# A change to a kernel

A Trainium2 kernel in raw Bass. Each change is traced through the code before it is run; then its result is given, and at the end why.

## The inputs

From the reference program:

~~~python
D_MODEL = 1024
BATCH = 1
SEQ = 1024
DEPTH = 2
N_MIXERS = 2
N_ATTN_LAYERS = (DEPTH + 1) // 2
N_POOL_LAYERS = DEPTH // 2
N_HEADS = 8
HEAD_DIM = D_MODEL // (2 * N_HEADS)
V_DIM = 2 * HEAD_DIM
QK_WIDTH = 2 * N_HEADS * HEAD_DIM
ROT_DIM = HEAD_DIM // 4
ROPE_THETA = 500000.0
Q_BLOCK = 128
SUBLN_EPS = 1e-5
POOL_WINDOWS = (2, 4, 8, 16)
N_POOL_GROUPS = len(POOL_WINDOWS)
POOL_GROUP_DIM = D_MODEL // N_POOL_GROUPS
N_GROUPS = 4
EXPERTS_PER_GROUP = 8
N_EXPERTS = N_GROUPS * EXPERTS_PER_GROUP
TOP_K = 2
D_EXPERT = D_MODEL // 2
MOE_BLOCK = 128
ROUTER_BIAS_SCALE = 0.01
DEEPNORM_ALPHA = (2 * DEPTH) ** 0.25
DEEPNORM_BETA = (8 * DEPTH) ** -0.25
LN_EPS = 1e-5
CHUNK = 64
EPS = 1e-6
ROPE_THETA_2 = 10000.0
RET_HEADS = 4
RET_HEAD_DIM = 64
RET_WIDTH = RET_HEADS * RET_HEAD_DIM
MLA_HEADS = 8
MLA_NOPE = 64
MLA_ROPE = 32
MLA_V = 64
MLA_WIDTH = MLA_HEADS * MLA_V
MLA_Q_RANK = 256
MLA_KV_RANK = 128
GLA_HEADS = 4
GLA_DK = 32
GLA_DV = 64
GLA_KWIDTH = GLA_HEADS * GLA_DK
def setup_inputs(seed=0):
    out = dict(first_inputs(seed))
    for name, value in second_inputs(seed + 1).items():
        if name != "x":
            out[name + "_2"] = value
    return out
def setup_inputs(seed=0):
    import zlib
    import numpy as np
    out = dict(_drawn_inputs(seed))
    spreads = {}
    factors = {'attn_lk1': 3.566,
     'attn_lq2': 4.2,
     'attn_sub_g': 4.379,
     'pool_scale': 6.112,
     'moe_b_grp_router': 6.973,
     'moe_b_exp_router': 5.045,
     'norm_w_2': 6.9,
     'ada_b_2': 2.87,
     'mla_q_norm_2': 8.0,
     'w_uq_2': 2.723,
     'mla_kv_norm_2': 8.0,
     'gla_b_g2_2': 8.0,
     'gla_norm_2': 8.0,
     'final_norm_2': 2.874}
    for name, (base, spread) in spreads.items():
        noise = np.random.default_rng([zlib.crc32(name.encode()), seed]).standard_normal(out[name].shape)
        drawn = base * np.exp(spread * noise) if base else spread * noise
        out[name] = jnp.asarray(drawn.astype(out[name].dtype))
    for name, factor in factors.items():
        out[name] = (out[name] * factor).astype(out[name].dtype)
    return out
~~~

## The kernel

This version passes the check below. Parts that the changes do not touch are left out, as marked.

~~~python
import math
from contextlib import ExitStack
import numpy as np
import concourse.bass as bass
from concourse import mybir
F32 = mybir.dt.float32
F32R = mybir.dt.float32r
I32 = mybir.dt.int32
F16 = mybir.dt.float16
ALU = mybir.AluOpType
ACT = mybir.ActivationFunctionType
AX = mybir.AxisListType
# ... lines 13 to 16 left out
KC = D // P
HALF = 512
HEADS = 8
HD = 64
VD = 2 * HD
QKV = 3 * D
ROT = HD // 4
LAMBDA_INIT = 0.8 - 0.6 * math.exp(0.0)
ALPHA = 4 ** 0.25
LN_EPS = 1e-5
RMS_EPS = 1e-6
NEG = -1.0e30
NOWHERE = 65536.0
GROUPS, PER_GROUP = 4, 8
EXPERTS = GROUPS * PER_GROUP
DE = D // 2
OVER = 2 * SEQ // P
BLOCKS = EXPERTS + OVER
BCOLS = BLOCKS + 2
POOL_WINDOWS = (2, 4, 8, 16)
PG = D // len(POOL_WINDOWS)
RH, RD = 4, 64
MH, NOPE, ROPE_D, MV = 8, 64, 32, 64
MQ = NOPE + ROPE_D
MQR, MKVR = 256, 128
GH, GDK, GDV, GRANK = 4, 32, 64, 16
CH = 64
COLS = {}
_at = 0
for _n, _w in (("rq", 256), ("rk", 256), ("rv", 256), ("rz", 256), ("mq", 256), ("mkv", 128), ("mkr", 32),
               ("mz", 512), ("gq", 128), ("gk", 128), ("gv", 256), ("gg", 16), ("gz", 256)):
    COLS[_n] = (_at, _at + _w)
    _at += _w
IN_COLS = _at
NCHUNK = 6
CW = IN_COLS // NCHUNK
def constant_parts():
    p = np.arange(P)[:, None]
    c = np.arange(P)[None, :]
    f = np.float32
    parts = {
        "ident": (p == c).astype(f),
        "causal": np.where(c > p, f(NEG), f(0)),
        "chunked": np.where((c >= CH) & (p < CH), f(NEG), f(0)),
        "before": (p < c).astype(f),
        "iota": np.broadcast_to(np.arange(P, dtype=f), (P, P)),
        "token": (p + P * np.arange(TILES)[None, :]).astype(f),
    }
    inv = f(500000.0) ** (-np.arange(0, ROT, 2, dtype=f) / f(ROT))
    ang = np.arange(SEQ, dtype=f)[:, None] * inv[None, :].astype(f)
    for name, t in (("rcos", np.cos(ang)), ("rsin", np.sin(ang))):
        parts[name] = t.astype(f).reshape(TILES, P, ROT // 2).transpose(1, 0, 2).reshape(P, -1)
    parts["inv"] = np.broadcast_to(f(10000.0) ** (-np.arange(RD // 2, dtype=f) / f(RD // 2)), (P, RD // 2))
    lg = np.log1p(-np.exp2(-5.0 - np.arange(RH, dtype=f))).astype(np.float64)
    j, i = np.arange(P)[:, None, None] % CH, np.arange(CH)[None, None, :]
    scale = RD ** -0.5
    parts["decay"] = (np.exp(lg[None, :, None] * np.abs(i - j)) * scale).reshape(P, -1)
    head = 2 * np.arange(2)[None, :, None] + (np.arange(P) // RD)[:, None, None]
    parts["rqw"] = np.exp(lg[head] * (np.arange(P)[None, None, :] % CH + 1.0)).reshape(P, -1)
    parts["rkw"] = np.exp(lg[None, :] * (CH - 1.0 - np.arange(P)[:, None] % CH)) * scale
    parts["ra"] = np.exp(CH * lg[head[:, :, 0]])
    parts["ghead"] = (p // GDK == np.arange(GH)[None, :]).astype(f)
    parts["scan"] = np.broadcast_to((np.arange(P) % CH != 0).astype(f), (P, P))
    parts["past"] = (np.arange(CH)[None, :] >= p % CH).astype(f)
    return {n: np.ascontiguousarray(a, dtype=f) for n, a in parts.items()}
def inverse_counts():
    t = np.arange(SEQ)
    return np.stack([1.0 / np.minimum(t + 1, w) for w in POOL_WINDOWS]).astype(np.float32).reshape(1, -1)
LINE, STEP, ROW = 64, 32, 2048
FIRST = 16512
FILLED = [0]
def lined(nc, stack, name, shape, dt=F32, wide=False):
    def take(label, size, *form):
        FILLED[0] += size
        t = stack.enter_context(nc.sbuf_tensor(label, *form))
        stack.callback(lambda: FILLED.__setitem__(0, FILLED[0] - size))
        return t
    size = -(-4 * math.prod(shape[1:]) // STEP) * STEP
    line = ROW if dt == F32R and size >= ROW and wide else LINE
    gap = -(FILLED[0] + FIRST) % line
# ... lines 97 to 102 stand in the diff
    def __enter__(self):
        self.stack = ExitStack()
        self.sems = []
        return self
    def sb(self, name, shape, dt=F32):
        return lined(self.nc, self.stack, f"{self.name}_{name}", shape, dt, self.name[:3] in ("qkv", "exp"))
# ... lines 109 to 122 stand in the diff
    def __call__(self, ins):
        self.n += 1
        ins.then_inc(self.sem, 1)
        return ins
    def wait(self):
        self.eng.wait_ge(self.sem, self.base + self.n)
def rows(ap, i):
    return ap[i * P:(i + 1) * P, :] if isinstance(i, int) else ap[bass.ds(i * P, P), :]
SETTLED = []
def settle(eng):
    eng.sem_inc(SETTLED[-1], 1)
class Angles:
    def __init__(self, ph, K, positions, tabs):
        self.K, self.positions, self.tabs = K, positions, tabs
        n = RD // 2
        self.pi, self.pf = ph.sb("pos_i", [P, TILES], I32), ph.sb("pos_f", [P, TILES])
        self.ang, self.kf = ph.sb("ang", [P, TILES, n]), ph.sb("kf", [P, TILES, n])
        self.r, self.t = ph.sb("rest", [P, 2, TILES, n]), ph.sb("tabs", [P, 2, TILES, n])
        self.ki = ph.sb("ki", [P, TILES, n], I32)
        self.p_in, self.own, self.r_ready, self.t_ready, self.t_stored = (
            ph.sem(n) for n in ("p_in", "ang_own", "rest_ready", "tabs_ready", "tabs_stored"))
    def load(self, nc, sp):
        with nc.allow_non_contiguous_dma(reason="1024 positions"):
            sp.dma_start(self.pi[:, :], self.positions.rearrange("o (t p) -> p (o t)", p=P)).then_inc(self.p_in, 16)
    def reduce(self, dve):
        two_pi = 2 * math.pi
        c1 = 6.28125
        c2 = float(np.float32(np.round((two_pi - c1) * 2 ** 22) / 2 ** 22))
        c3 = two_pi - c1 - c2
        ch = Chain(dve, self.own)
        pf, ang, kf, ki = self.pf, self.ang, self.kf, self.ki
        shape = [P, TILES, RD // 2]
        def step(ins):
            ch(ins)
            ch.wait()
        dve.wait_ge(self.p_in, 16)
        step(dve.tensor_copy(pf[:, :], self.pi[:, :]))
        step(dve.tensor_tensor(ang[:, :, :], pf[:, :].unsqueeze(2).to_broadcast(shape),
                               self.K["inv"].unsqueeze(1).to_broadcast(shape), ALU.mult))
        for n, turn in enumerate((0.25, 0.0)):
            r = self.r[:, n, :, :]
            step(dve.tensor_scalar(kf[:, :, :], ang[:, :, :], 1.0 / two_pi, turn, ALU.mult, ALU.add))
            step(dve.tensor_copy(ki[:, :, :], kf[:, :, :]))
            step(dve.tensor_copy(kf[:, :, :], ki[:, :, :]))
            step(dve.scalar_tensor_tensor(r, kf[:, :, :], -c1, ang[:, :, :], ALU.mult, ALU.add))
            step(dve.scalar_tensor_tensor(r, kf[:, :, :], -c2, r, ALU.mult, ALU.add))
            step(dve.scalar_tensor_tensor(r, kf[:, :, :], -c3, r, ALU.mult, ALU.add))
            step(dve.tensor_scalar(r, r, turn * two_pi, None, ALU.add))
            for op, whole in ((ALU.is_gt, -1), (ALU.is_lt, 1)):
                step(dve.tensor_scalar(kf[:, :, :], r, -whole * math.pi, whole * two_pi, op, ALU.mult))
                step(dve.tensor_tensor(r, r, kf[:, :, :], ALU.add))
            dve.tensor_scalar(r, r, 3.1415925, -3.1415925, ALU.min, ALU.max).then_inc(self.r_ready, 1)
    def sines(self, act):
        act.wait_ge(self.r_ready, 2)
        act.activation(self.t[:, :, :, :], self.r[:, :, :, :], ACT.Sin).then_inc(self.t_ready, 1)
    def store(self, sp):
        sp.wait_ge(self.t_ready, 1)
        sp.dma_start(self.tabs, self.t[:, :, :, :]).then_inc(self.t_stored, 16)
        sp.wait_ge(self.t_stored, 16)
def part_hi(act, hi, src):
    return act.copy(hi, src)
def part_lo(dve, lo, src, hi):
    return dve.tensor_tensor(lo, src, hi.bitcast(F32), ALU.subtract)
def split_turn(t):
    return [2 * t - 2, 2 * t - 1] if 1 <= t <= TILES // 2 else []
class OutRows(Phase):
    EARLY = KC // 2
    def __init__(self, nc, name, src, place):
        super().__init__(nc, name)
        self.src, self.place = src, place
    def __enter__(self):
        super().__enter__()
        self.raw_in = [self.sem(f"raw_in{k}") for k in range(KC)]
        return self
    def raw(self, weights, k):
        n = k % self.EARLY
        return (self.place if k < self.EARLY else weights.raw["gate"])[:, n * D:(n + 1) * D]
    def load(self, sp, weights, ks):
        for k in ks:
            sp.dma_start(self.raw(weights, k), self.src[k * P:(k + 1) * P, :]).then_inc(self.raw_in[k], 16)
# ... lines 203 to 231 left out
    for _ in range(n):
# ... lines 233 to 803 left out
def with_constants(nc, stack, consts, body):
    parts = constant_parts()
    width = sum(a.shape[1] for a in parts.values())
# ... lines 807 to 812 left out
    SETTLED.append(nc.alloc_semaphore("settled"))
# ... lines 814 to 1114 left out
        before, iota_h = ph.sb("before_h", [P, P], F16), ph.sb("iota_h", [P, P], F16)
# ... lines 1116 to 1933 left out
def phase_project(nc, K, name, x, w_in, q_norm, w_uq, kv_norm, w_ukv, mod, tabs, proj, mq, mk, mkv, head, experts=None):
# ... lines 1935 to 1941 left out
    with Phase(nc, name) as ph:
# ... lines 1943 to 1993 left out
        def split_at(s, t):
            if s + 1 >= NP:
                return []
            if cb is not None and s == 0:
                return {4: [0, 1], 5: [2, 3, 4], 6: [5, 6, 7]}.get(t, [])
# ... lines 1999 to 3010 left out
def kernel(**inputs):
# ... lines 3012 to 3019 left out
    packed = np.concatenate(list(constant_parts().values()), axis=1)
# ... lines 3021 to 3028 left out
~~~

## The check

Each version is built for the chip and then run in the instruction-level simulator with its race detector on. The run must end, and the outputs must be finite and agree with the reference within bounds. A version can fail by a data race, a semaphore race, a deadlock, NaN or inf, wrong values, a read of memory that it has not written, or a refusal by the build. The simulator fills memory that was never written with NaN and refuses most reads of bytes that still belong to an earlier tile.

## Change 1, to the kernel above

~~~diff
--- before.py
+++ after.py
@@ -97,6 +97,7 @@
     if size >= 256 and gap:
         take(f"{name}_gap", gap, [P, gap // 4], F32)
     return take(name, size, shape, dt)
+CLEARED = {}
 class Phase:
     def __init__(self, nc, name):
         self.nc, self.name = nc, name
@@ -109,14 +110,15 @@
     def ps(self, name, shape):
         return self.stack.enter_context(self.nc.psum_tensor(f"{self.name}_{name}", shape, F32))
     def sem(self, name):
-        s = self.nc.alloc_semaphore(f"{self.name}_{name}")
+        oldest = min(self.nc.free_semaphores, key=lambda n: (CLEARED.get(n, -1), n))
+        s = self.nc.alloc_semaphore(f"{self.name}_{name}", num=oldest)
         self.sems.append(s)
         return s
     def __exit__(self, *exc):
         self.stack.close()
         if exc[0] is None:
             self.nc.clear_and_free_semaphores(self.sems)
-            self.nc.all_engine_barrier()
+            CLEARED.update((s.num, len(CLEARED) and max(CLEARED.values()) + 1) for s in self.sems)
 class Chain:
     def __init__(self, eng, sem, base=0):
         self.eng, self.sem, self.base, self.n = eng, sem, base, 0
~~~

### Trace

1. Hunk by hunk.
   - Hunk 1 adds a module dictionary `CLEARED`, keyed by semaphore number.
   - Hunk 2, in `Phase.sem`, picks `oldest` from `nc.free_semaphores` by stamp and passes `num=oldest`. In `Phase.__exit__` it deletes `self.nc.all_engine_barrier()` after `clear_and_free_semaphores` and stamps the freed numbers. No buffer, bank, shape or wait value changes.

2. How do the stamps evolve? The generator in `CLEARED.update(...)` is consumed pair by pair. For the first semaphore freed, `len(CLEARED)` is 0, so the stamp is 0. For the second, `max(...) + 1` is 1. A first phase with 20 semaphores gets 0 to 19; the next phase's get 20 and up. Each `max` finishes before its pair is inserted, so no iterator over the dictionary is open during an insertion. If a number is freed again, its old stamp is replaced by a larger one. The line closes correctly, including for the first phase.

3. What does the key choose? `(CLEARED.get(n, -1), n)` puts numbers never cleared first, in numeric order, then the longest-cleared. With phase N freeing a set S_N last, S_N holds the largest stamps, so phase N+1 touches S_N only once every other free number is spent. The chosen number leaves the free pool on allocation, so two calls within a phase get different numbers. The `num=` parameter and `s.num` are builder interfaces whose definitions are not printed; nothing shown contradicts them.

4. What did the deleted barrier order? It came after the clear, so it held every engine back from using a semaphore before its zeroing. Without it an engine may enter phase N+1 while the clear of S_N is pending. Can it increment a number in S_N? Only if phase N+1 was given one. The chip has 256 semaphores per core, of which some are reserved. Printed classes show modest use: `Angles` takes 5 and `OutRows` takes `KC` = 1024/128 = 8 for `raw_in`. Totals of the large phases are in lines left out, so the margin cannot be formed, though two neighbouring phases would have to use up almost the whole pool.

5. Does phase N+2 or a later one see the clear completed? The clear's engine issues it before its work for phase N+1. The clear at the exit of N+1 must already be ordered after the waits of all engines in N+1, since otherwise the starting version would have an unordered clear against a wait. That earlier join therefore also stands between the clear of S_N and phase N+2. The block lines that make the join are left out; the kernel's passing clears need it.

6. Does data lose an order? The deleted barrier stood after the clear. SBUF and PSUM space is reused after `self.stack.close()`, with phase N+1 writing bytes phase N read. The join before the clear must cover engines that waited on phase semaphores. Would it be one-way, releasing only the clearing engine? Then another engine could run ahead and write reused bytes. No printed line shows such a one-way join; a symmetric one at block end suffices for memory, with DMA completion closed by waits such as `sp.wait_ge(self.t_stored, 16)` in `Angles.store`.

7. Initial values: does any wait assume a number freshly zeroed? `Chain` waits for `self.base + self.n` from base 0, and `act.wait_ge(self.r_ready, 2)` needs a start of 0. Never-used numbers start clear, and reused ones were zeroed at least a phase earlier by steps 3 to 5. A stale value could let a wait through early only on a too-small pool.

8. What of nested phases, and the `settled` semaphore? A semaphore held by an outer phase is absent from the free pool, so inner phases cannot take it. Two exits back to back issue two clears with no join between, and then both sets are the newest in stamp; the next phase still avoids them if others remain. `SETTLED` comes from `nc.alloc_semaphore("settled")`, is held apart from any `Phase`, and is never freed by `__exit__`. That keeps `settle` counts untouched.

9. Scattered numbers: later phases may hold non-contiguous numbers. The call passes the explicit list `self.sems`, so the clear is asked for exactly those; no printed line asks for a span.

10. Weighing: no certain fault follows from the printed lines. The riskiest new access is the first increment in phase N+1 against the pending clear from phase N, closed by the `min(... CLEARED.get(n, -1) ...)` line, which steers allocation away from the newest numbers. The remaining doubt is the unseen semaphore count, which would surface as a semaphore race. The forecast is a pass.

Verdict before the run: it passes the check (chance of passing: 73 in 100).

### Result

The version passed the check. It also gave the right result on a Trainium2 chip.

## Why change 1 passed

A near version failed with a semaphore race:

~~~text
SemaphoreRace: Activation (I-9825) increments semaphore 176:out1_x_hi from 0 to 1 but is not ordered after Pool (I-9062), which cleared it: on hardware the increment may land before that and be discarded.
~~~

From that version to this one:

~~~diff
--- before.py
+++ after.py
@@ -98,5 +98,5 @@
         take(f"{name}_gap", gap, [P, gap // 4], F32)
     return take(name, size, shape, dt)
-NEWEST = [0]
+CLEARED = {}
 class Phase:
     def __init__(self, nc, name):
@@ -111,7 +111,6 @@
         return self.stack.enter_context(self.nc.psum_tensor(f"{self.name}_{name}", shape, F32))
     def sem(self, name):
-        free = sorted(self.nc.free_semaphores)
-        NEWEST[0] = next((n for n in free if n > NEWEST[0]), free[0])
-        s = self.nc.alloc_semaphore(f"{self.name}_{name}", num=NEWEST[0])
+        oldest = min(self.nc.free_semaphores, key=lambda n: (CLEARED.get(n, -1), n))
+        s = self.nc.alloc_semaphore(f"{self.name}_{name}", num=oldest)
         self.sems.append(s)
         return s
@@ -120,4 +119,5 @@
         if exc[0] is None:
             self.nc.clear_and_free_semaphores(self.sems)
+            CLEARED.update((s.num, len(CLEARED) and max(CLEARED.values()) + 1) for s in self.sems)
 class Chain:
     def __init__(self, eng, sem, base=0):
~~~

The deleted `self.nc.all_engine_barrier()` had kept every engine from using a freed semaphore until its clear was done. Without it, what protects a reused number is the choice in `sem`: `min(self.nc.free_semaphores, key=lambda n: (CLEARED.get(n, -1), n))`. It takes numbers never freed by a phase first, then the one cleared longest ago. `CLEARED.update(...)` stamps each freed number above all earlier ones, so the pending clear is on the numbers picked last.

The near version also lacked the barrier but walked upward by number: `next((n for n in free if n > NEWEST[0]), free[0])`. Number order is not clearing order. A number held by a longer-lived phase can be freed just before the walk arrives at it, and is then handed out at once. Its message shows the result: Activation (I-9825) incremented semaphore 176, `out1_x_hi`, with nothing ordering it after the Pool instruction (I-9062) that cleared it, so on hardware the increment could be discarded. Which phase held 176 before is not printed; the longer-lived holder is likely. The rule comes from the message: an increment must be ordered after the clear of its semaphore. The changed lines meet it by distance in clearing order, given that later phases' joins, in lines left out, order the older clears.

The trace in hindsight. The forecast was right. Step 3 decided it, with step 4: the key defers the newest cleared numbers, and the deleted barrier matters only for those. The recount of step 2 holds: first stamp 0, second 1, 20 semaphores give 0 to 19. `KC` = 1024/128 = 8 and the 5 semaphores of `Angles` hold too. The "therefore" in step 5 is too strong: a clear that passes only needs the other engines ordered before it, and that one-way join would not hold those engines back until the older clear of S_N is done. The join orders the older clear only if it also holds the other engines back until the clearing engine arrives. Steps 5 and 6 rested on such a join in lines left out, and step 4 on an unseen count of semaphores. The pass settles for the simulator that the free pool was wide enough, that `num=` is accepted, and that memory reuse stayed ordered without the barrier; the chip run gave the right result. Step 8 named the nested phases but did not see that they are the likely reason why age, and not number, must steer the choice.

To carry over. When a barrier after a semaphore clear is removed, check that the allocator hands out numbers by how long ago they were cleared. A walk in numeric order can reach a number that was cleared a moment before.
